# A change to a kernel

A Trainium2 kernel in Tile. Each change is traced through the code before it is run; then its result is given, and at the end why.

## The inputs

From the reference program:

~~~python
D_MODEL = 1024
BATCH = 1
SEQ = 512
DEPTH = 1
ATTN_HEADS = 8
ATTN_KV_HEADS = 2
ATTN_GROUP = ATTN_HEADS // ATTN_KV_HEADS
ATTN_HEAD_DIM = 64
ATTN_WIDTH = ATTN_HEADS * ATTN_HEAD_DIM
KV_WIDTH = ATTN_KV_HEADS * ATTN_HEAD_DIM
WINDOW = 128
ATTN_BLOCK = 128
HGRN_HEADS = 4
HGRN_DK = 128
HGRN_DV = 128
HGRN_WIDTH = HGRN_HEADS * HGRN_DK
HGRN_V_WIDTH = HGRN_HEADS * HGRN_DV
HGRN_CHUNK = 32
N_BRANCHES = 2
IN_WIDTH = ATTN_WIDTH + 2 * KV_WIDTH + 2 * HGRN_WIDTH + 2 * HGRN_V_WIDTH + N_BRANCHES * D_MODEL
PEER_HEADS = 8
PEER_N_KEYS = 128
PEER_N_EXPERTS = PEER_N_KEYS * PEER_N_KEYS
PEER_KEY_DIM = 128
PEER_TOPK = 16
PEER_TOKEN_BLOCK = 128
EPS = 1e-6
MASK_VALUE = -1e30
NSA_HEADS = 8
NSA_KV_GROUPS = 2
NSA_HPG = NSA_HEADS // NSA_KV_GROUPS
NSA_HEAD_DIM = 64
NSA_WIDTH = NSA_HEADS * NSA_HEAD_DIM
NSA_KV_WIDTH = NSA_KV_GROUPS * NSA_HEAD_DIM
CMP_BLOCK = 32
CMP_STRIDE = 16
CMP_HIDDEN = 128
SLC_BLOCK = 64
SLC_TOPK = 16
WINDOW_2 = 512
N_BRANCH = 3
MLA_HEADS = 8
def setup_inputs(seed=0):
    out = dict(first_inputs(seed))
    for name, value in second_inputs(seed + 1).items():
        if name != "x":
            out[name + "_2"] = value
    return out
def setup_inputs(seed=0):
    import zlib
    import numpy as np
    out = dict(_drawn_inputs(seed))
    spreads = {}
    factors = {'hgrn_lb_logits': 4.482,
     'hgrn_norm_g': 3.29,
     'norm_final_g': 2.875,
     'ada_b_2': 8.0,
     'norm_g_2': 8.0,
     'cmp_pos_2': 8.0,
     'cmp_k_w1_2': 6.258,
     'cmp_k_w2_2': 5.691,
     'q_norm_g_2': 8.0,
     'w_q_up_2': 2.933,
     'kv_norm_g_2': 8.0,
     'final_norm_g_2': 2.843}
    for name, (base, spread) in spreads.items():
        noise = np.random.default_rng([zlib.crc32(name.encode()), seed]).standard_normal(out[name].shape)
        drawn = base * np.exp(spread * noise) if base else spread * noise
        out[name] = __import__('jax').numpy.asarray(drawn.astype(out[name].dtype))
    for name, factor in factors.items():
        out[name] = (out[name] * factor).astype(out[name].dtype)
    return out
~~~

## The kernel

This version passes the check below. Parts that the changes do not touch are left out, as marked.

~~~python
import itertools
import math
from contextlib import ExitStack
import numpy as np
import concourse.bass as bass
import concourse.tile as tile
from concourse import mybir
from concourse._compat import with_exitstack
F32 = mybir.dt.float32
F32R = mybir.dt.float32r
BF = mybir.dt.bfloat16
I32 = mybir.dt.int32
# ... lines 13 to 17 left out
S = 512
# ... lines 19 to 25 left out
class Base:
# ... lines 27 to 31 left out
        self.flip, self.slot, self.slots = 0, -1, []
    def loads(self, ctx, bufs):
        self.wp = ctx.enter_context(self.tc.tile_pool(name="wp", bufs=bufs, reuse_waits="tile"))
    def splits(self, ctx, bufs, side=None):
        pool = ctx.enter_context(self.tc.tile_pool(name="pp", bufs=bufs, reuse_waits="tile", side=side))
# ... lines 37 to 49 left out
    def split(self, hi, lo, src, engine=None):
        self.nc.scalar.activation(hi, src, AF.Copy)
        (engine or self.nc.vector).tensor_tensor(lo, src, hi.bitcast(F32), op=OP.subtract)
# ... lines 53 to 55 left out
        raw = self.wp.tile([128, 1024], F32, name="raw")
        self.nc.sync.dma_start(raw[:, :n], src)
        return raw
    def parts(self, raw, n=1024, engine=None):
        self.slot = (self.slot + 1) % len(self.slots)
        pool = self.slots[self.slot]
        hi = pool.tile([128, 1024], F32R, name="whi")
        lo = pool.tile([128, 1024], F32R, name="wlo")
        self.split(hi[:, :n], lo[:, :n], raw[:, :n], engine)
        return hi, lo
    def stream(self, srcs, ahead):
        def steps():
            raws, at, nxt = [], 0, None
            for i in range(len(srcs) + 1):
                while at < min(len(srcs), i + ahead):
                    raws.append(self.fetch(*srcs[at]))
                    at += 1
# ... lines 73 to 116 left out
    def turn_half(self, h, y, tt, half, bank="tp"):
# ... lines 118 to 121 left out
        ks, ts = slice(half * 4, half * 4 + 4), slice(tt * 128, (tt + 1) * 128)
        p = p.rearrange("p (k t) -> p k t", k=4)
        self.split(h[0][:, ks, ts], h[1][:, ks, ts], p)
# ... lines 125 to 136 left out
HG_H, CH = 4, 32
def weave_us(main, fill):
    due = 0.0
    for us in main:
        due += us
        while due > 0:
            c = next(fill, None)
# ... lines 144 to 147 left out
def weave(main, fill, per):
    due = 0.0
    for cost in main:
        due += cost
        while due >= per:
            due -= per
            next(fill, None)
def block1(K):
    nc, tc, A = K.nc, K.tc, K.A
    x_v = A["x"].rearrange("(t p) d -> p t d", p=128)
    with ExitStack() as bctx:
# ... lines 159 to 164 left out
        with tc.manual_schedule(), tc.tile_pool(name="nrm", bufs=1, reuse_waits="tile") as T0:
# ... lines 166 to 187 left out
            rows = [K.bank() for _ in range(2)]
# ... lines 189 to 202 left out
            for tt in range(NT + 2):
# ... lines 204 to 212 left out
                if tt in (3, 4):
                    first.append(K.parts(raw.pop(0), engine=nc.gpsimd))
        P = bctx.enter_context(tc.tile_pool(name="b1", bufs=1))
# ... lines 216 to 238 left out
        def to_tok(pool, dst, p):
# ... lines 240 to 242 left out
            for tt in range(NT):
                ts = slice(tt * 128, (tt + 1) * 128)
                nc.tensor.transpose(p[:, ts], f[:, ts], K.ident)
            K.copy(dst, p.rearrange("p (a b) -> p a b", b=128))
        vh = P.tile([128, HG_H, NT, 128], F32, name="vh")
# ... lines 248 to 250 left out
        def fill_hgrn():
# ... lines 252 to 256 left out
            for hh in range(HG_H):
                to_tok(P, vh[:, hh], col_f())
                yield
            for hh in range(HG_H):
                K.copy(hgs[:, hh], col_f())
                yield
        actx = ExitStack()
        Q = actx.enter_context(tc.tile_pool(name="attn", bufs=1, reuse_waits="tile"))
        qT = Q.tile([128, 4, S], F32, name="qT")
        kT = Q.tile([128, S], F32, name="kT")
        av = Q.tile([128, NT, 128], F32, name="av")
        K.copy(kT, col_f())
        to_tok(P, av, col_f())
        for j in range(4):
            K.copy(qT[:, j], col_f())
        ya = [P.tile([128, 4, S], F32R, name="y_hi"), P.tile([128, 4, S], F32R, name="y_lo")]
        negm = P.tile([128, NT, 8], F32, name="negm")
        sums = P.tile([128, NT, 8], F32, name="sums")
        yo = Q.tile([128, NT, 512], F32, name="yo")
        class Pair:
            def __init__(self, tt, j, o):
                self.tt, self.j, self.o = tt, j, o
                self.k0 = max(tt - 1, 0)
                self.n = (tt + 1 - self.k0) * 128
                self.heads = [(i, j + 4 * i, slice(i * 64, (i + 1) * 64)) for i in range(2)]
            def scores(self):
                tt, n = self.tt, self.n
                sc = [K.bank("sc")[:, :n] for _ in range(2)]
                for i, hh, ps_ in self.heads:
                    nc.tensor.matmul(sc[i], qT[ps_, self.j, tt * 128:(tt + 1) * 128],
                                     kT[ps_, self.k0 * 128:(tt + 1) * 128], start=True, stop=False)
                for i, hh, ps_ in self.heads:
                    nc.tensor.matmul(sc[i], K.identb, abias[:, hh, 256 - n:], start=False, stop=True)
                m = Q.tile([128, 2], F32, name="sm_m", bufs=3)
                for i, hh, ps_ in self.heads:
                    nc.vector.tensor_reduce(m[:, i:i + 1], sc[i], axis=AX.X, op=OP.max)
                    nc.vector.tensor_scalar(m[:, i:i + 1], m[:, i:i + 1], 0.125, sinks[:, hh:hh + 1], op0=OP.mult, op1=OP.max)
                    nc.vector.tensor_scalar(negm[:, tt, hh:hh + 1], m[:, i:i + 1], -1.0, None, op0=OP.mult)
                self.p = [Q.tile([128, 256], F32, name="sm_p", bufs=2) for _ in range(2)]
                for i, hh, ps_ in self.heads:
                    nc.scalar.activation(self.p[i][:, :n], sc[i], AF.Exp, bias=negm[:, tt, hh:hh + 1], scale=0.125,
                                         accum_out=sums[:, tt, hh:hh + 1])
            def turn(self):
                self.pt = []
                for p in self.p:
                    tp = K.bank("tp")
                    for c in range(0, self.n, 128):
                        nc.tensor.transpose(tp[:, c:c + 128], p[:, c:c + 128], K.ident)
                    self.pt.append(Q.tile([128, 256], F32, name="sm_pt", bufs=4))
                    K.copy(self.pt[-1][:, :self.n], tp[:, :self.n])
            def values(self):
                for i, hh, ps_ in self.heads:
                    for c in range(self.n // 128):
                        nc.tensor.matmul(self.o[:, (2 * self.j + i) * 64:(2 * self.j + i + 1) * 64],
                                         self.pt[i][:, c * 128:(c + 1) * 128], av[:, self.k0 + c, ps_],
                                         start=c == 0, stop=(c + 1) * 128 == self.n)
                if self.j == 3:
                    finish(self.tt, self.o)
        def finish(tt, o):
            es = Q.tile([128, 8], F32, name="es", bufs=2)
            nc.vector.tensor_tensor(es, negm[:, tt], sinks, op=OP.add)
            nc.scalar.activation(es, es, AF.Exp)
            nc.vector.tensor_tensor(es, es, sums[:, tt], op=OP.add)
            nc.vector.reciprocal(es, es)
            nc.vector.tensor_tensor(yo[:, tt].rearrange("p (j g d) -> p g j d", g=2, d=64),
                                    o.rearrange("p (j g d) -> p g j d", g=2, d=64),
                                    es.rearrange("p (g j) -> p g j", g=2)[:, :, :, None].to_broadcast([128, 2, 4, 64]),
                                    op=OP.mult)
        def attention():
            last = None
            for tt in range(NT):
                o = K.bank("o")
                for j in range(4):
                    u = Pair(tt, j, o)
                    u.scores()
                    yield 2.0
                    u.turn()
                    if last:
                        last.values()
                    last = u
            last.values()
            for j in range(4):
                p = K.bank("tp")
                for tt in range(NT):
# ... lines 341 to 349 stand in the diff
        def fill_gates():
            ada = modulation(K, P, csil)
            for c in range(KT):
                K.copy(ga[:, c], col_f())
                yield
                next(ada)
            nc.scalar.activation(ga, ga, AF.Sigmoid)
            for c2 in range(4):
                w = K.granule(WP[c2])
                for cc in range(2):
                    c = c2 * 2 + cc
                    p = K.proj_f(w, ya, 4, cc * 512)
                    nc.vector.tensor_tensor(ga[:, c], ga[:, c], p, op=OP.mult)
                yield
                next(ada)
            for c in range(KT):
                K.copy(gh[:, c], col_f())
                yield
                next(ada)
            for _ in ada:
                pass
        hctx = ExitStack()
        T = hctx.enter_context(tc.tile_pool(name="hgrn", bufs=1, reuse_waits="tile"))
        NC = S // CH
        cmask = T.tile([128, 128], I32, name="bmask")
        nc.vector.memset(cmask, 0)
        for j in range(4):
            js = slice(j * CH, (j + 1) * CH)
            nc.vector.tensor_scalar(cmask[js, js], K.jp[js, js], 0.0, None, op0=OP.is_ge)
        scm = T.tile([128, NC, CH], F32, name="scm")
        nc.vector.memset(scm, 1.0)
        nc.vector.memset(scm[:, :, 0:1], 0.0)
        at = T.tile([128, NT, 128], F32, name="at")
        nc.vector.memset(at, 0.0)
        lf = T.tile([128, HG_H, S], F32, name="lf")
        nc.scalar.activation(lf, qh, AF.Sigmoid)
        nc.vector.tensor_tensor(qh, qh, lf, op=OP.mult)
        nc.scalar.activation(lf, hgs, AF.Sigmoid)
        nc.vector.tensor_tensor(hgs, hgs, lf, op=OP.mult)
        nc.scalar.activation(lf, kh, AF.Sigmoid)
        for hh in range(HG_H):
            nc.vector.tensor_scalar(lf[:, hh], lf[:, hh], omlb[:, hh:hh + 1], lb[:, hh:hh + 1],
                                    op0=OP.mult, op1=OP.add)
            nc.vector.tensor_scalar(kh[:, hh], lf[:, hh], -1.0, 1.0, op0=OP.mult, op1=OP.add)
        nc.scalar.activation(lf, lf, AF.Ln)
        def hgrn(yh):
            for hh in range(HG_H):
                b = T.tile([128, S], F32, name="b")
                nc.vector.tensor_tensor_scan(b, scm.rearrange("p a b -> p (a b)"), lf[:, hh], 0.0,
                                             op0=OP.mult, op1=OP.add)
                b3 = b.rearrange("p (c t) -> p c t", t=CH)
                blast = b3[:, :, CH - 1:CH]
                e = T.tile([128, S], F32, name="e", bufs=2)
                qd = T.tile([128, S], F32, name="qd")
                nc.scalar.activation(e, b, AF.Exp)
                nc.vector.tensor_tensor(qd, qh[:, hh], e, op=OP.mult)
                e = T.tile([128, S], F32, name="e", bufs=2)
                ki = T.tile([128, S], F32, name="ki")
                nc.scalar.activation(e, b, AF.Exp, scale=-1.0)
                nc.vector.tensor_tensor(ki, kh[:, hh], e, op=OP.mult)
                dec = T.tile([128, NC], F32, name="dec")
                nc.scalar.activation(dec, blast.rearrange("p c t -> p (c t)"), AF.Exp)
                e = T.tile([128, S], F32, name="e", bufs=2)
                nc.vector.tensor_tensor(e.rearrange("p (c t) -> p c t", t=CH), blast.to_broadcast([128, NC, CH]),
                                        b3, op=OP.subtract)
                nc.scalar.activation(e, e, AF.Exp)
                ke = T.tile([128, S], F32, name="ke")
                nc.vector.tensor_tensor(ke, kh[:, hh], e, op=OP.mult)
                yield 1.0
                p = K.bank("sc")
                for tt in range(NT):
                    ts = slice(tt * 128, (tt + 1) * 128)
                    nc.tensor.matmul(p[:, ts], ki[:, ts], qd[:, ts], start=True, stop=True)
                nc.vector.copy_predicated(at, cmask[:, None, :].to_broadcast([128, NT, 128]),
                                          p.rearrange("p (a b) -> p a b", b=128))
                p = K.bank("tp")
                for tt in range(NT):
                    ts = slice(tt * 128, (tt + 1) * 128)
                    nc.tensor.transpose(p[:, ts], ke[:, ts], K.ident)
                keT = T.tile([128, NT, 128], F32, name="keT")
                K.copy(keT.rearrange("p a b -> p (a b)"), p)
                yield 1.0
                st = T.tile([128, NC, 128], F32, name="st")
                nc.gpsimd.memset(st[:, 0], 0.0)
                ds = [K.bank("sc" if j < 2 else "tp") for j in range(4)]
                for c in range(NC - 1):
                    tt, j = divmod(c, 4)
                    js = slice(j * CH, (j + 1) * CH)
                    nc.tensor.matmul(ds[j][:, tt * 128:(tt + 1) * 128], keT[js, tt], vh[js, hh, tt], start=True, stop=True)
                for tt in range(NT):
                    for j in range(4):
                        c, cs = tt * 4 + j, slice(tt * 128, (tt + 1) * 128)
                        if c == 0:
                            nc.vector.tensor_copy(st[:, 1], ds[j][:, cs])
# ... lines 444 to 458 stand in the diff
                hss = T.tile([128, NT], F32, name="hss")
                nc.vector.tensor_reduce(hss, sq, axis=AX.X, op=OP.add)
                hr = T.tile([128, NT], F32, name="hr")
# ... lines 462 to 467 stand in the diff
                f = T.tile([128, S], F32, name="yf", tag="e", bufs=2)
                nc.vector.scalar_tensor_tensor(f, p, gh_col, hgs[:, hh], op0=OP.mult, op1=OP.mult)
                K.split(yh[0][:, hh], yh[1][:, hh], f)
# ... lines 471 to 479 stand in the diff
            w = K.granule(WP[4 + c2])
            for cc in range(2):
                c = c2 * 2 + cc
                p = K.proj_f(w, yh, 4, cc * 512)
                nc.vector.tensor_tensor(gh[:, c], gh[:, c], p, op=OP.mult)
                nc.gpsimd.tensor_tensor(gh[:, c], gh[:, c], ga[:, c], op=OP.add)
                K.split(mh[0][:, c], mh[1][:, c], gh[:, c])
        w_out = [K.granule(A["w_out"][g]) for g in range(2)]
        hctx.close()
    return mh, w_out
PH, PK, TOPK = 8, 128, 16
LENS = [TOPK // (i + 1) for i in range(TOPK)]
OFFS = [sum(LENS[:i]) for i in range(TOPK)]
NCAND = sum(LENS)
ND = 3
NDT = ND * 128
AHEAD = 42
USTEP = (1, 3, 5)
OHL = 2
FS = 4
FC = 26
FU = 40
PER_B, PER_C = (1.0, 1.5)
TAIL = 14
RATE = 2.7
GB = 4
UF, VF = 2, 2
OT = 8
GT = 32
GA = 4
SCRATCH = {"modrows": (3, D), "gates": (NDT // (GT), 128, PK, GT), "x1_spill": (S, D)}
def top16(K, pool, work, n, tag):
    nc = K.nc
    rest = [pool.tile([128, n], F32, name="rest_" + tag, bufs=len(work)) for _ in work]
    for vals, idx, src in work:
        nc.vector.max(out=vals[:, 0:8], in_=src)
    for (vals, idx, src), r in zip(work, rest):
        nc.vector.match_replace(out=r, in_to_replace=vals[:, 0:8], in_values=src, imm_value=-3.0e38)
    for vals, idx, src in work:
        nc.vector.max_index(out=idx[:, 0:8], in_max=vals[:, 0:8], in_values=src)
    for (vals, idx, src), r in zip(work, rest):
        nc.vector.max(out=vals[:, 8:16], in_=r)
    for (vals, idx, src), r in zip(work, rest):
        nc.vector.max_index(out=idx[:, 8:16], in_max=vals[:, 8:16], in_values=r)
def peer(K, mh, w_out):
    with ExitStack() as ctx:
        ctx.enter_context(K.tc.manual_schedule())
        return peer_body(K, mh, w_out, ctx)
def peer_body(K, mh, w_out, ctx):
    nc, tc, A = K.nc, K.tc, K.A
    K.psum(ctx, mm=4, tp=2, o=2)
    P = ctx.enter_context(tc.tile_pool(name="peer", bufs=1))
    idx0 = P.tile([128, PH * TOPK], I32, name="idx0")
    gate0 = P.tile([128, PH * TOPK], F32, name="gate0")
    act0 = P.tile([128, PH * TOPK], F32, name="act0")
    w0 = P.tile([128, PH * TOPK], F32, name="w0")
    sctx = ctx.enter_context(ExitStack())
    h0 = P.tile([128, D], F32, name="h0")
    x1d = A["x1_spill"].rearrange("(t p) d -> p t d", p=128)
    uctx = ctx.enter_context(ExitStack())
    U = uctx.enter_context(tc.tile_pool(name="usplit", bufs=2, reuse_waits="tile", side="right"))
    acts, up = {}, {}
    act0_ = P.tile([128, NDT], F32, name="act_0")
    def u_stream():
        raw, ws = {}, {}
        def fetch(a):
            if a < PK:
                raw[a] = K.fetch(A["peer_uT"][a])
        def split(a):
            if a >= PK or a in ws:
                return
            engine = nc.gpsimd if a < FC else None
            if a < FS:
                ws[a] = [U.tile([128, 1024], F32R, name="u" + n) for n in ("hi", "lo")]
                K.split(*ws[a], raw.pop(a), engine)
            else:
                ws[a] = K.parts(raw.pop(a), engine=engine)
        for a in range(UF):
            fetch(a)
            split(a)
# ... lines 560 to 582 left out
    with ExitStack() as c0:
        R = c0.enter_context(tc.tile_pool(name="h2", bufs=1, reuse_waits="tile"))
        K.splits(c0, 6, "right")
        K.slot = 1
# ... lines 587 to 590 left out
        def out_half(p, tt, half, g):
            ts, w = slice(tt * 128, (tt + 1) * 128), w_out[half * 4 + g]
            for kk in range(2):
                k, s_ = g * 2 + kk, slice(kk * 512, (kk + 1) * 512)
                K.mm3(p, (mh[0][:, k, ts], mh[1][:, k, ts]), (w[0][:, s_], w[1][:, s_]), k == 0, k == KT - 1)
# ... lines 596 to 619 left out
        for tt in (3, 0):
# ... lines 621 to 633 left out
        for _ in range(2 * (1 + len(USTEP))):
# ... lines 635 to 637 left out
    with tc.tile_pool(name="route", bufs=1, reuse_waits="tile") as R:
# ... lines 639 to 648 left out
        If = R.tile([128, 2, PH, TOPK + 1], F32, name="If")
        nc.gpsimd.memset(If, 0.0)
        V = R.tile([128, NT, 2, PH, TOPK], F32, name="V")
        I = R.tile([128, NT, 2, PH, TOPK], U32, name="I")
# ... lines 653 to 657 left out
        for _ in range(1 + len(USTEP)):
            next(early)
        for c in range(NQ + 2):
            if c < NQ:
                pj[c] = K.proj_f(next(next_q), h)
            if 1 <= c <= NQ:
                p = K.bank("tp")
                for tt in range(NT):
                    ts = slice(tt * 128, (tt + 1) * 128)
                    nc.tensor.matmul(p[:, ts], qs[c - 1][:, ts], keys[:, c - 1], start=True, stop=True)
# ... lines 668 to 672 left out
            if c >= 2:
                hh, p_ = divmod(c - 2, 2)
# ... lines 675 to 681 left out
        slots = sctx.enter_context(tc.tile_pool(name="slots", bufs=1, reuse_waits="tile", side="right"))
# ... lines 683 to 686 left out
        RB = bctx.enter_context(tc.tile_pool(name="decode", bufs=1, reuse_waits="tile"))
        def decode(tt):
# ... lines 689 to 710 left out
            at = RB.tile(kh, BF, name="at")
            nc.vector.tensor_copy(at, pos.rearrange("p h k -> p k h"))
# ... lines 713 to 717 left out
            nc.vector.tensor_tensor(ge, at[:, None].to_broadcast(shk), row_at, op=OP.is_ge)
# ... lines 719 to 733 left out
            nc.vector.tensor_tensor(at, at, oi, op=OP.subtract)
# ... lines 735 to 741 left out
            nc.vector.tensor_tensor(ge, at[:, None].to_broadcast(shk), rank_at, op=OP.is_ge)
# ... lines 743 to 774 left out
        for tt in range(NT):
            weave(decode(tt), early, PER_B)
# ... lines 777 to 779 left out
    def gate_build(G):
# ... lines 781 to 802 left out
        st = None
        for ch in range(nch):
            if ch + OHL < nch:
                onehots(ch + OHL)
            s_, o_ = divmod(ch, per)
            if o_ == 0:
                st = G.tile([128, PK, GT], F32, name="gst", bufs=1) if s_ % 2 else \
                    K.xp.tile([128, PK, GT], F32, name="gst", tag="x1")
            B, Ag = hots.pop(ch)
            for t4 in range(0, OT, 4):
# ... lines 813 to 818 left out
                nc.scalar.activation(st[:, :, t0:t0 + 4].rearrange("p a t -> p t a"),
                                     p.rearrange("p (t a) -> p t a", t=4), AF.Copy)
                yield 1.0
            if o_ == per - 1:
                for a in range(0, PK, PK // 2):
                    nc.scalar.dma_start(gd[s_][:, a:a + PK // 2], st[:, a:a + PK // 2])
    with tc.tile_pool(name="gbuild", bufs=1, reuse_waits="tile") as G:
        weave(gate_build(G), early, PER_C)
    for _ in early:
        pass
# ... lines 829 to 866 left out
    def first_tile():
        rows = [E.tile([128, D], F32, name="gath", bufs=GB) for _ in range(3)]
        rows_2(K, rows)
        nc.sync.dma_start(x[0], x1d[:, 0])
        for _ in gs:
            pass
# ... lines 873 to 877 left out
        yield from norms_2(K, x[0], rows, E.tile([128, D], F32, name="gath", bufs=GB), junk, h2, 0, "o")
# ... lines 879 to 883 left out
    vacc = [[K.bank("mm") if d < 2 else K.bank("tp") for _ in range(2)] for d in range(ND)]
    vraw, vw, wp = {}, {}, {}
# ... lines 886 to 893 left out
    for a in range(-1, PK):
# ... lines 895 to 916 left out
        for d in range(ND):
            ts = slice(d * 128, (d + 1) * 128)
            for half in range(2):
                cs = slice(half * 512, (half + 1) * 512)
                K.mm3(vacc[d][half], (wh[:, ts], wl[:, ts]), (w[0][:, cs], w[1][:, cs]), a == 0, a == PK - 1)
# ... lines 922 to 931 left out
    for _ in first:
        pass
    for tt in (2, 3):
# ... lines 935 to 1040 left out
def block2(K, x, h, wq, out):
    nc, tc, A = K.nc, K.tc, K.A
    with ExitStack() as ctx:
        K.psum(ctx, mm=2, sc=2, tp=2, o=2)
        P = ctx.enter_context(tc.tile_pool(name="b2", bufs=1, reuse_waits="tile"))
# ... lines 1046 to 1050 left out
        for tt in range(NT):
# ... lines 1052 to 1060 left out
        def proj_tile(ws, kper, cols, tt, a=h, nk=KT):
            p = K.bank()
            ts = slice(tt * 128, (tt + 1) * 128)
            for k in range(nk):
                w, s_ = ws[k // kper], slice(k % kper * cols, (k % kper + 1) * cols)
                K.mm3(p[:, :cols], (a[0][:, k, ts], a[1][:, k, ts]), (w[0][:, s_], w[1][:, s_]), k == 0, k == nk - 1)
            return p
        with ExitStack() as c1:
            K.splits(c1, 6, "right")
            with tc.tile_pool(name="b2p", bufs=1, reuse_waits="tile", side="right") as T:
                rows = T.tile([128, 3, D], F32, name="rows")
                rows_2(K, [rows[:, i] for i in range(3)])
                def norm_tile(tt):
                    y = T.tile([128, D], F32, name="y", bufs=2)
                    junk = T.tile([128, D], BF, name="sqj")
                    for _ in norms_2(K, x[tt], [rows[:, i] for i in range(3)], y, junk, h, tt, "tp"):
                        pass
# ... lines 1078 to 1085 left out
                def heads_n(tt):
                    flat = qk.pop(tt).rearrange("p a b -> p (a b)")
                    ts = slice(tt * 128, (tt + 1) * 128)
                    for dst, c0, n in ((qn, 0, 4), (kn, 512, 2)):
# ... lines 1090 to 1094 left out
                        if n == 4:
                            nc.scalar.activation(dst[:, :, ts], p, AF.Copy, scale=0.125)
                        else:
                            nc.vector.tensor_copy(dst[:, :, ts], p)
# ... lines 1099 to 1202 left out
        def key_units(tt):
            ts = slice(tt * 128, (tt + 1) * 128)
            for br in range(2):
                o = shared_bank()
                for hh in range(NSA_H):
                    j, g = hh % 4, hh // 4
                    gs = slice(g * 64, (g + 1) * 64)
                    u = Unit(tt, qn[gs, j, ts], kn[gs, br, :(tt + 1) * 128], sums[:, tt, 1 + br, hh:hh + 1],
# ... lines 1211 to 1223 left out
        def mla_units(tt):
            ts = slice(tt * 128, (tt + 1) * 128)
# ... lines 1226 to 1234 left out
            for hh in range(MLA_H):
                u = Unit(tt, qF[:, hh, ts], kF[:, hh, :(tt + 1) * 128], ms[:, hh:hh + 1],
# ... lines 1237 to 1248 left out
        def attention():
            line, after = [None] * (LAG + LAGV + 1), None
            for u in itertools.chain(units(), (None,) * (LAG + LAGV + 2)):
                if isinstance(u, float):
                    yield u
                    continue
                while u and u.needs and u.needs not in done:
                    yield 1.0
                if u:
                    u.scores()
                yield u.us if u else 0.5
                if after:
                    while "z" not in done:
                        yield 1.0
                    after()
                    after = None
                line = [u] + line[:LAG + LAGV]
                if line[LAG]:
                    line[LAG].turn()
                if line[LAG + LAGV]:
                    line[LAG + LAGV].values()
                    after = line[LAG + LAGV].post and line[LAG + LAGV].post()
        def mix(tt, o, k0):
# ... lines 1272 to 1274 left out
            ks, ts = slice(k0, k0 + 4), slice(tt * 128, (tt + 1) * 128)
            mt = late["T"].tile([128, 4, 128], F32, name="mt", bufs=2)
            nc.vector.tensor_tensor(mt, p.rearrange("p (j t) -> p j t", j=4), late["z"][k0 // 4][:, :, ts], op=OP.mult)
            m = late["m"]
            K.split(m[0][:, ks, ts], m[1][:, ks, ts], mt)
# ... lines 1280 to 1334 left out
        def blocks():
            with tc.tile_pool(name="cmp", bufs=1, reuse_waits="tile", side="right") as T:
# ... lines 1337 to 1398 left out
        def heads(T):
# ... lines 1400 to 1420 left out
            for tt in range(NT):
                ts = slice(tt * 128, (tt + 1) * 128)
                p, pv = K.bank(), K.bank()
                for o, cs in ((p, slice(0, 512)), (pv, slice(512, 1024))):
                    K.mm3(o, (lat[0][:, 2, ts], lat[1][:, 2, ts]), (w[0][:, cs], w[1][:, cs]), True, True)
# ... lines 1426 to 1452 left out
        def out_tiles(tts):
            for half in range(2):
                cs = slice(half * 512, (half + 1) * 512)
                def product(tt, p, w, g):
                    ts = slice(tt * 128, (tt + 1) * 128)
                    for kk in range(2):
                        k, s_ = g * 2 + kk, slice(kk * 512, (kk + 1) * 512)
                        K.mm3(p, (late["m"][0][:, k, ts], late["m"][1][:, k, ts]), (w[0][:, s_], w[1][:, s_]),
# ... lines 1461 to 1488 left out
        def fill():
            with ExitStack() as r:
                R = r.enter_context(tc.tile_pool(name="mla", bufs=1, reuse_waits="tile", side="right"))
                with tc.tile_pool(name="sqs", bufs=1, reuse_waits="tile", side="right") as tmp:
# ... lines 1493 to 1518 left out
        f = fill()
        weave_us(attention(), f)
        for _ in f:
            pass
        actx.close()
        K.splits(ctx, 2)
        for i, _ in enumerate(out_tiles((2, 3))):
# ... lines 1526 to 1617 left out
~~~

## The check

Each version is built for the chip and then run in the instruction-level simulator with its race detector on. The run must end, and the outputs must be finite and agree with the reference within bounds. A version can fail by a data race, a semaphore race, a deadlock, NaN or inf, wrong values, a read of memory that it has not written, or a refusal by the build. The simulator fills memory that was never written with NaN and refuses most reads of bytes that still belong to an earlier tile. Tile gives a tile its slot at its first write; tiles of one tag take their slots in the order in which the code first writes them, while other ready work may be reordered; a deadlock over slots is found when the kernel is built. The race detector takes semaphore waits and drains, with what follows from them, as order. Queue order serves between TensorE's matmuls and transposes, except in the row-tile case below; on another engine it does not order a compute instruction's write after an earlier compute instruction's read, whatever the distance. It also counts as data races, when nothing orders them, two engines on one PSUM bank and 32-partition quadrant, reads included; two matmuls from different row tiles of one tiling mode into one bank and quadrant; and two Pool instructions in which different Q7 cores both read or both write the same 16 partitions, the cores being counted from each operand's start partition. A wait on an engine's compute instruction covers its earlier compute instructions. Most reads of SBUF or PSUM bytes last written under another tensor's name are refused, padding included.

## Change 1, to the kernel above

~~~diff
--- before.py
+++ after.py
@@ -341,9 +341,10 @@
                     nc.tensor.transpose(p[:, tt * 128:(tt + 1) * 128], yo[:, tt, j * 128:(j + 1) * 128], K.ident)
                 K.split(ya[0][:, j], ya[1][:, j], p)
         fill = fill_hgrn()
-        weave(attention(), fill, 2.0)
-        for _ in fill:
-            pass
+        with tc.manual_schedule(engines={nc.tensor.engine}):
+            weave(attention(), fill, 2.0)
+            for _ in fill:
+                pass
         actx.close()
         gh = K.xp.tile([128, KT, S], F32, name="gh", tag="x1")
         WP = A["w_proj"]
@@ -444,15 +445,14 @@
                         elif c + 1 < NC:
                             nc.vector.scalar_tensor_tensor(st[:, c + 1], st[:, c], dec[:, c:c + 1], ds[j][:, cs],
                                                            op0=OP.mult, op1=OP.add)
-                    yield 0.5
+                yield 1.0
                 o = K.bank("o")
                 for tt in range(NT):
-                    ts = slice(tt * 128, (tt + 1) * 128)
-                    nc.tensor.matmul(o[:, ts], at[:, tt], vh[:, hh, tt], start=True, stop=False)
-                    for j in range(4):
-                        c = tt * 4 + j
-                        nc.tensor.matmul(o[j * 32:(j + 1) * 32, ts], qd[:, c * CH:(c + 1) * CH], st[:, c],
-                                         start=False, stop=True, tile_position=(0, j * 32))
+                    nc.tensor.matmul(o[:, tt * 128:(tt + 1) * 128], at[:, tt], vh[:, hh, tt], start=tt == 0, stop=False)
+                for c in range(NC):
+                    tt, j = divmod(c, 4)
+                    nc.tensor.matmul(o[j * 32:(j + 1) * 32, tt * 128:(tt + 1) * 128], qd[:, c * CH:(c + 1) * CH], st[:, c],
+                                     start=False, stop=c >= NC - 4, tile_position=(0, j * 32))
                 o3 = o.rearrange("p (t v) -> p t v", v=128)
                 sq = T.tile([128, NT, 128], F32, name="sq", tag="e", bufs=2)
                 nc.scalar.activation(sq.rearrange("p a b -> p (a b)"), o, AF.Square)
@@ -462,6 +462,7 @@
                 K.rsqrt_mean(hr, hss, 128)
                 y = T.tile([128, NT, 128], F32, name="y", tag="ki")
                 nc.vector.tensor_tensor(y, o3, hr[:, :, None].to_broadcast([128, NT, 128]), op=OP.mult)
+                yield 1.0
                 p = K.bank("tp")
                 for tt in range(NT):
                     nc.tensor.transpose(p[:, tt * 128:(tt + 1) * 128], y[:, tt], K.ident)
@@ -471,9 +472,10 @@
                 yield 1.0
         yh = [T.tile([128, 4, S], F32R, name="yh_hi"), P.tile([128, 4, S], F32R, name="yh_lo", tag="y_lo")]
         fill = fill_gates()
-        weave(hgrn(yh), fill, 1.0)
-        for _ in fill:
-            pass
+        if True:
+            weave(hgrn(yh), fill, 1.0)
+            for _ in fill:
+                pass
         nc.scalar.activation(gh, gh, AF.Sigmoid)
         mh = [K.hp.tile([128, KT, S], F32R, name="hT_hi"), K.hp.tile([128, KT, S], F32R, name="hT_lo")]
         for c2 in range(4):
~~~

### Trace

1. The diff, hunk by hunk.
 - Hunk 1: `weave(attention(), fill, 2.0)` and its drain loop go under `tc.manual_schedule(engines={nc.tensor.engine})`. This fixes the TensorE order over the tags sc, tp, o, the default bank, sm_p, sm_pt and the `hgs`/`vh` targets.
 - Hunk 2: in `hgrn`, `yield 0.5` per `tt` becomes one `yield 1.0` after the state loop. The products into bank `o` become four `at` matmuls with `start=tt == 0`, then sixteen `qd` matmuls with `stop=c >= NC - 4`.
 - Hunk 3: a new `yield 1.0` between the write of `y` (tag "ki") and the allocation of the "tp" bank.
 - Hunk 4: `if True:` around the weave and its drain, which alters nothing.

2. Hunk 1, first trips. With `tt=0, j=0`, `scores()` writes two sc banks, and Exp writes two `sm_p` tiles (both slots). After a possible fill step, `turn()` transposes each into a tp bank and copies to `sm_pt` slots 0 and 1. `last` is None. With `j=1`, `scores()` needs sc banks that the earlier Exp has read, and its Exp needs the `sm_p` slots that pair 0's transposes release. Those transposes stand earlier on TensorE. `turn()` then takes `sm_pt` slots 2 and 3, and `last.values()` reads slots 0 and 1.

3. Does fixed program order on TensorE make a cycle over `sm_pt`? At `j=2`, `turn()` needs slots 0 and 1 back. Their last reader is `values()` of pair 0, emitted in the `j=1` trip. The wait points backward. At most two pairs are live (4 tiles) against `bufs=4`. At the last pair, (3,3), `turn()` takes the slots of pair (3,1), whose `values()` came one trip earlier; the trailing `last.values()` needs nothing new. No cycle.

4. Bank `o` across `tt`: `o = K.bank("o")` for `tt=1` is named before `values()` of pair (0,3) runs, but its slot is taken at its first write. That write is `values()` of pair (1,0), which follows `values()` of (0,3) and `finish(0, o)`. Even a single slot would serve. The final `tp` transposes read `yo` from `finish`, also earlier.

5. Fill steps between: `fill_hgrn` does `to_tok(P, vh[:, hh], col_f())` and `K.copy(hgs[:, hh], col_f())`. The transposes in `to_tok` read `f`, and `K.copy` drains the bank within the same step. No printed bank is held over a yield there. `col_f` and the weight stream's first lines are left out, so their slots cannot be counted; only TensorE is fixed, and the copies, splits and DMAs that feed it remain free. In every printed case a TensorE instruction waits only on work written earlier.

6. Is there a row-tile conflict in `scores()`? Heads 0 and 1 contract partitions 0–63 and 64–127, two row tiles, but they write `sc[0]` and `sc[1]`, separate tiles and so separate banks. Closed by `sc = [K.bank("sc")[:, :n] for _ in range(2)]`.

7. Hunk 2, accumulation. The old form issued `start=True` for every `tt`. Now the sequence on one bank is:
 - `tt=0`: output `o[:, 0:128]`, 128 partitions, start. By the Trainium skill's PSUM page this clears the written bits of the whole 2 KiB bank on all four quadrants, then sets those of columns 0–127.
 - `tt=1..3`: columns 128–511, no start, bits clear, so they overwrite and set. NaN or an earlier tile's bytes there are not added.
 - `c=0`: `tt=0, j=0`, `o[0:32, 0:128]`, bits set, adds `qd[:, 0:32]` against `st[:, 0]`, which is zeros from the memset.
 - `c=6`: `tt=1, j=2`, `o[64:96, 128:256]`, `qd[:, 192:224]`, adds.
 - `c=15`: `tt=3, j=3`, `o[96:128, 384:512]`, `qd[:, 480:512]`, adds.
 Each of the 16 blocks gets one `at` product and one state product, as before. No start follows, so no partial sum loses its bits.

8. Could `tt=1` run before the starting `tt=0`, since hunk 4 leaves the order to the scheduler? Then the later start would clear its bits and `c=4..7` would overwrite it. All four `at` matmuls need the same `copy_predicated` into `at` and a `vh[:, hh]` written by one copy, so `tt=0` is never the later one to become ready. The bank's slot is also obtained at the tile's first write, in code order `tt=0`, and dependencies are kept by bank, TensorE pairs in queue order. Each `qd` matmul overlaps the columns of its own `at` matmul and so follows it. The order holds.

9. Does `stop` only at `c=12..15` matter? Columns 0–383 never get a stop. The same PSUM page says `last_mm` has no observable effect on hardware. The four stops do end the group once per quadrant, j = 0 to 3. `Square` reads `o` after all twenty writes and on another engine, so it gets a semaphore wait. No value depends on the flag.

10. Legality of `tile_position=(0, j * 32)`: the stationary `qd[:, c*CH:(c+1)*CH]` is [128, 32], the output is 32 partitions from `j*32`, and the column tile matches the start partition. All contract over 128 rows from row 0, so no two row tiles meet in the bank. Column tiles write disjoint partitions.

11. State sources: `st[:, c]` for c = 1..15 is written by `tensor_copy` and `scalar_tensor_tensor` before the matmuls are emitted, and `st[:, 0]` by GpSimd. Reads are tracked under the same tile. `qd` stays live: its next tile is written only in the next head.

12. Yields. Old sums per head: 1 + 1 + 4×0.5 + 1 = 5; new: five of 1.0 = 5. Before the split into `yh`, both give 4 fill steps. This matters because `yh_lo` uses tag "y_lo", the slot of `ya[1]`, whose last readers are the `proj_f(w, ya, ...)` steps of `fill_gates`, steps 9 to 12. Is the wait of `yh_lo` on later-written work worse now? The first write of `yh[1][:, 0]` stands after 4 steps, as it did. It would be a cycle if order were forced here, but hunk 4 is `if True:`, not a manual schedule, so the later gate products can run ahead. While it waits, `f` holds one of two "e" slots; the gate steps use none of "e", "ki" or `o`.

13. Do the moved yields hold banks across fill? After the state loop all `ds` readers are already emitted, where the old yields left two sc and two tp banks half read. At the yield after `y`, `o` has had its last reader (`o3` in the product for `y`). Only `y` in tag "ki" is carried, and no printed gate step takes that tag. The lines of `modulation` are left out, but no bank whose readers are still unwritten is carried over the new yields.

14. Weighing. The riskiest new access is the `at` matmul at `tt=1..3` with `start=False` on columns not yet written; it is closed by `start=tt == 0` clearing the whole bank on all quadrants first. Second is the fixed TensorE order in attention, where every traced slot wait points backward; the unprinted weight ring and the build's handling of the `engines=` argument leave some doubt, with a deadlock the likeliest fault. The forecast is a pass.

Verdict before the run: it passes the check (chance of passing: 82 in 100).

### Result

The version passed the check.

## Why change 1 passed

A near version deadlocked:

~~~text
DeadlockException: Deadlock detected!
Tile yh_lo_1588 (needed by I-1848, InstTensorTensor from kernel.py::52) is waiting for a slot of tag 'y_lo' of pool 'b1' (bufs=1); all of that tag's slots are held by y_lo_476.
Tile b_2469 (needed by I-2470, InstTensorScalarPtr from kernel.py::399) is waiting for a slot of tag 'b' (without tag= or offset=, a tile's tag is its name) of pool 'hgrn' (bufs=1); all of that tag's slots are held by b_2177.
Tile st_2569 (needed by I-2570, InstMemset from kernel.py::434) is waiting for a slot of tag 'st' (without tag= or offset=, a tile's tag is its name) of pool 'hgrn' (bufs=1); all of that tag's slots are held by st_2281.
[cut]
~~~

From that version to this one:

~~~diff
--- before.py
+++ after.py
@@ -342,5 +342,5 @@
                 K.split(ya[0][:, j], ya[1][:, j], p)
         fill = fill_hgrn()
-        if True:
+        with tc.manual_schedule(engines={nc.tensor.engine}):
             weave(attention(), fill, 2.0)
             for _ in fill:
@@ -473,5 +473,5 @@
         yh = [T.tile([128, 4, S], F32R, name="yh_hi"), P.tile([128, 4, S], F32R, name="yh_lo", tag="y_lo")]
         fill = fill_gates()
-        with tc.manual_schedule(engines={nc.tensor.engine}):
+        if True:
             weave(hgrn(yh), fill, 1.0)
             for _ in fill:
~~~

The change could most easily have broken at `weave(hgrn(yh), fill, 1.0)`, where `yh_lo` reuses the slot of tag "y_lo" from `ya[1]`. That slot is freed only by the four `proj_f(w, ya, 4, cc * 512)` fill steps, numbers 9 to 12. With five yields per head, step 12 is written after head 2's second yield, behind that head's score matmuls and `ke` transposes.

Here `if True:` leaves TensorE unordered, so the gate products can run ahead of those matmuls. The near version put `tc.manual_schedule(engines={nc.tensor.engine})` there, and its build stopped with `yh_lo_1588` waiting for `y_lo_476`.

The message is cut, so the rest of the cycle is likely. Heads 0 and 1 each leave a `yf` tile waiting to be split, which fills both slots of tag "e". Head 2's Exp then finds no slot, so its matmuls, and step 12 behind them, never run. The printed waits of `b_2469` on `b_2177` and `st_2569` on `st_2281` fit head 3 waiting on head 2.

The deciding rule comes from the code and the message: with `bufs=1`, a slot's release must not stand, in a forced engine order, behind work that needs that slot, directly or through other full slots.

In bank `o`, `start=tt == 0` clears the bits of the whole bank, so the later columns overwrite and then add.

The trace in hindsight. The forecast was right. Step 12 decided it: it named `yh_lo` on "y_lo", put the last readers at fill steps 9 to 12, and said a forced order would be a cycle, which the near version's message bears out. It stopped at one held "e" slot and did not follow head 1's `yf` into the second. Step 8 rests partly on how the builder keeps bank dependencies, and steps 5 and 13 on left-out `col_f` and `modulation` lines. The pass settles step 14's doubt about the weight ring and `engines=` at build; it settles nothing about the chip.

To carry over. When one engine's order is forced around two woven generators, check for each `bufs=1` tag shared between them that the last reader of the old tile is written before any work on that engine that needs the new tile, directly or through other full slots.
